# A change to a kernel

A Trainium2 kernel in Tile. Each change is traced through the code before it is run; then its result is given, and at the end why.

## The inputs

From the reference program:

~~~python
D_MODEL = 1024
BATCH = 1
SEQ = 512
DEPTH = 1
HEAD_DIM = 64
ROPE_DIM = HEAD_DIM // 4
ROPE_THETA = 500000.0
NORM_EPS = 1e-6
ATTN_SCALE = HEAD_DIM ** -0.5
NSA_HEADS = 8
NSA_GROUPS = 2
NSA_REP = NSA_HEADS // NSA_GROUPS
CMP_LEN = 32
CMP_STRIDE = 16
CMP_HIDDEN = 256
SEL_BLOCK = 64
SEL_TOPN = 8
WINDOW = 512
WIN_QBLOCK = 128
NSA_QCHUNK = 64
MOBA_HEADS = 8
MOBA_BLOCK = 256
MOBA_TOPK = 3
MOBA_QCHUNK = 16
PAD_MULT = 256
D_FF = ((-(-8 * D_MODEL // 3)) + 255) // 256 * 256
PLE_DIM = 256
IN_SPLITS = ((NSA_HEADS * HEAD_DIM,) + (NSA_GROUPS * HEAD_DIM,) * 6 + (3 * NSA_HEADS,)
             + (MOBA_HEADS * HEAD_DIM,) * 3 + (D_MODEL, D_MODEL))
IN_COLS = sum(IN_SPLITS)
IN_CUTS = tuple(int(c) for c in np.cumsum(IN_SPLITS)[:-1])
kernel_name = 'hybrid_nsa_moba_swiglu_ple'
_drawn_inputs = setup_inputs
def setup_inputs(seed: int = 0) -> dict:
    key = jax.random.key(seed)
    ks = jax.random.split(key, 25)
    def normal(k, shape, scale):
        return jax.random.normal(k, shape, jnp.float32) * scale
    def gain(k, n):
        return 1.0 + 0.1 * jax.random.normal(k, (DEPTH, n), jnp.float32)
    L, dh = DEPTH, HEAD_DIM
    nsa_w, moba_w = NSA_HEADS * dh, MOBA_HEADS * dh
    return {
        'x': normal(ks[0], (BATCH, SEQ, D_MODEL), 1.0),
        'p': normal(ks[1], (DEPTH, BATCH, SEQ, PLE_DIM), 1.0),
        'positions': jnp.tile(jnp.arange(SEQ, dtype=jnp.int32)[None, :], (BATCH, 1)),
        'g_mix': gain(ks[2], D_MODEL),
        'w_in': normal(ks[3], (L, D_MODEL, IN_COLS), D_MODEL ** -0.5),
        'nsa_q_gain': gain(ks[4], dh),
        'nsa_kc_gain': gain(ks[5], dh),
        'nsa_ks_gain': gain(ks[6], dh),
        'nsa_kw_gain': gain(ks[7], dh),
        'nsa_pe_k': normal(ks[8], (L, CMP_LEN, dh), 0.1),
        'nsa_pe_v': normal(ks[9], (L, CMP_LEN, dh), 0.1),
        'nsa_ck_w1': normal(ks[10], (L, CMP_LEN * dh, CMP_HIDDEN), (CMP_LEN * dh) ** -0.5),
        'nsa_ck_w2': normal(ks[11], (L, CMP_HIDDEN, dh), CMP_HIDDEN ** -0.5),
        'nsa_cv_w1': normal(ks[12], (L, CMP_LEN * dh, CMP_HIDDEN), (CMP_LEN * dh) ** -0.5),
        'nsa_cv_w2': normal(ks[13], (L, CMP_HIDDEN, dh), CMP_HIDDEN ** -0.5),
        'moba_q_gain': gain(ks[14], dh),
        'moba_k_gain': gain(ks[15], dh),
        'w_up_nsa': normal(ks[16], (L, nsa_w, D_MODEL), nsa_w ** -0.5),
        'w_up_moba': normal(ks[17], (L, moba_w, D_MODEL), moba_w ** -0.5),
        'w_out': normal(ks[18], (L, D_MODEL, D_MODEL), D_MODEL ** -0.5),
        'g_ffn': gain(ks[19], D_MODEL),
        'w_ffn_in': normal(ks[20], (L, D_MODEL, 2 * D_FF), D_MODEL ** -0.5),
        'w_ffn_out': normal(ks[21], (L, D_FF, D_MODEL), D_FF ** -0.5),
        'g_ple': gain(ks[22], D_MODEL),
        'w_ple_gate': normal(ks[23], (L, D_MODEL, D_MODEL), D_MODEL ** -0.5),
        'w_ple_proj': normal(ks[24], (L, PLE_DIM, D_MODEL), PLE_DIM ** -0.5),
    }
def setup_inputs(seed=0):
    import zlib
    import numpy as np
    out = dict(_drawn_inputs(seed))
    spreads = {}
    factors = {'nsa_q_gain': 7.878,
     'nsa_kc_gain': 8.0,
     'nsa_ks_gain': 8.0,
     'nsa_kw_gain': 8.0,
     'nsa_pe_k': 8.0,
     'nsa_pe_v': 4.021,
     'moba_q_gain': 7.311,
     'moba_k_gain': 7.804,
     'g_ple': 3.466}
    for name, (base, spread) in spreads.items():
        noise = np.random.default_rng([zlib.crc32(name.encode()), seed]).standard_normal(out[name].shape)
        drawn = base * np.exp(spread * noise) if base else spread * noise
        out[name] = __import__('jax').numpy.asarray(drawn.astype(out[name].dtype))
    for name, factor in factors.items():
        out[name] = (out[name] * factor).astype(out[name].dtype)
    return out
~~~

## The kernel

This version passes the check below. Parts that the changes do not touch are left out, as marked.

~~~python
from contextlib import ExitStack, nullcontext
import numpy as np
import concourse.bass as bass
import concourse.tile as tile
from concourse import mybir
from concourse._compat import with_exitstack
from concourse.masks import make_identity
F32 = mybir.dt.float32
F32R = mybir.dt.float32r
I32 = mybir.dt.int32
AF = mybir.ActivationFunctionType
OP = mybir.AluOpType
AX = mybir.AxisListType
PSUM = bass.MemoryType.PSUM
S = 512
D = 1024
KT = D // 128
QT = S // 128
DH = 64
DFF = 2816
NF = DFF // 128
PLAIN = 2
PHASE = 8
EPS = 1e-6
NCMP = 32
CH = 256
BIG = 1.0e30
WARM = 10
BIG_BUFS = 34
AHEAD = 7
FILL_RATE = (0.95, 0.65, 80)
BEFORE_UM = 3
BEGUN = 2
SCALE = "vvva"
OUT_ORDER = [[("11", 0), ("11", 1), ("t1", 0), ("t2", 0), ("t1", 1), ("t2", 1), ("21", 0), ("22", 0),
              ("t3", 0), ("t3", 1), ("21", 1), ("22", 1), ("t4", 0), ("t4", 1)],
             [("11", 0), ("t1", 0), ("21", 0), ("11", 1), ("t1", 1), ("t2", 0), ("t2", 1), ("21", 1),
              ("t3", 0), ("22", 0), ("22", 1), ("t3", 1), ("t4", 0), ("t4", 1)]]
TWO_SUMS = (3, 5, 7, 9, 11, 13, 15)
SEVEN = {"pg": ["11", "21", "t1", "t2", "t3", "22", "t4"],
         "wo": ["11", "t1", "t2", "21", "t3", "22", "t4"]}
INV_FREQ = [float.fromhex(v) for v in (
    "0x1.0000000000000p+0", "0x1.8d275e0000000p-3", "0x1.3411900000000p-5", "0x1.ddee9c0000000p-8",
    "0x1.72ba440000000p-10", "0x1.1f91f00000000p-12", "0x1.be21880000000p-15", "0x1.5a0f4e0000000p-17")]
def split_two_pi():
    from fractions import Fraction
    rest = Fraction(6283185307179586476925286766559, 10 ** 30)
    parts = []
    for _ in range(6):
        e = 0
        while rest * 2 ** e < 32:
            e += 1
        q = int(rest * 2 ** e)
        parts.append(float(Fraction(q, 2 ** e)))
        rest -= Fraction(q, 2 ** e)
    return parts
class Weights:
    def __init__(self, nc, pool, units):
        self.nc, self.pool, self.units = nc, pool, units
        self.raw, self.done, self.last, self.kept = {}, {}, None, {}
        self.n_raw = self.n_split = self.n_get = 0
        self.depth = 2
        self.between = self.more = None
    def load(self, upto):
        while self.n_raw < min(upto, len(self.units)):
            i = self.n_raw
            src, n, tag = self.units[i][1:]
            if tag != "wr" and self.more is None:
                return
            self.n_raw += 1
            if isinstance(src, str):
                continue
            pool, bufs = (self.pool if tag == "wr" else self.more), 3
            t = self.raw[i] = pool.tile([128, 1024], F32, name=f"wr{i}", tag=tag, bufs=bufs)
            if isinstance(src, tuple) and src[0] == "sum":
                src = self.added[src[0], src[1], src[3]][src[2]]
            if not isinstance(src, tuple) and len(src.shape) == 3:
                self.nc.sync.dma_start(t[:, :n].rearrange("p (q c) -> p q c", c=512), src.rearrange("q p c -> p q c"))
                continue
            if isinstance(src, tuple):
                for k, part in enumerate(src):
                    h = t[:, 512 * k:512 * k + 512]
                    if part is not None:
                        self.nc.sync.dma_start(h, self.added[part] if isinstance(part, tuple) else part)
                continue
            for a, b in self.pieces(i, n):
                (self.nc.sync if i else self.nc.scalar).dma_start(t[:, a:b], src[:, a:b])
    def pieces(self, i, n):
        return [(0, n // 2), (n // 2, n)] if i == 0 else [(0, n)]
    def halves(self, i, n):
        src = self.units[i][1]
        return [(0, 512), (512, 1024)] if isinstance(src, tuple) and src[0] != "sum" and n == 1024 else [(0, n)]
    def parts(self):
        i = self.n_split
        self.load(i + 1)
        self.n_split += 1
        key, src, n, tag = self.units[i]
        if isinstance(src, str):
            t, q = (self.kept[x] for x in src.split("+"))
            with self.tc.issue_after(self.low):
                self.nc.vector.tensor_add(t[:, :n], t[:, :n], q[:, :n])
        else:
            t = self.raw.pop(i)
        if key[0] == "fo" and not isinstance(src, str):
            self.kept[key[3]] = t
        if isinstance(src, tuple) and None in src:
            k = 512 * src.index(None)
            with self.tc.issue_after(self.low):
                self.nc.vector.tensor_add(t[:, k:k + 512], self.last[:, :512], self.last[:, 512:])
        self.last = t
        h = self.pool.tile([128, 1024], F32R, name=f"wh{i}", tag="wh", bufs=4)
        l = self.pool.tile([128, 1024], F32R, name=f"wl{i}", tag="wl", bufs=4)
        self.done[i] = (h, l)
        for a, b in self.pieces(i, n):
            for c, d in self.halves(i, n) if i else [(a, b)]:
                self.begun = self.nc.scalar.activation(h[:, c:d], t[:, c:d], AF.Copy).ins
            if i == a == 0:
                yield
            if self.between is not None and key[0] in ("ga", "um"):
                with self.tc.issue_after(self.between):
                    self.low = self.nc.gpsimd.tensor_tensor(l[:, a:b], t[:, a:b], h[:, a:b].bitcast(F32), op=OP.subtract).ins
            else:
                self.low = self.nc.vector.tensor_sub(l[:, a:b], t[:, a:b], h[:, a:b].bitcast(F32)).ins
            yield
    def split(self, upto):
        while self.n_split < min(upto, len(self.units)):
            run(self.parts())
    def ahead(self):
        self.split(self.n_get + 2)
    def get(self, key, more=True):
        i = self.n_get
        assert self.units[i][0] == key, (self.units[i][0], key)
        self.n_get += 1
        self.split(i + (self.depth if more else 1))
        self.load(i + AHEAD)
        return self.done.pop(i)
def run(gen):
    for _ in gen:
        pass
def weave(main, side, ratio=1.0, later=None, turn=0):
    acc, alive = 0.0, True
    for n, _ in enumerate(main):
        acc += ratio if later is None or n < turn else later
        while acc >= 1.0 and alive:
            acc -= 1.0
            try:
                next(side)
            except StopIteration:
                alive = False
# ... lines 150 to 152 left out
def delay(gen, n):
    for _ in range(n):
        yield
    yield from gen
def chain(*gens):
    for g in gens:
        yield from g
def ordered(pattern, **gens):
    for c in pattern:
        if c != ".":
            next(gens[c], None)
        yield
    for g in gens.values():
        run(g)
def steps(gen, n):
    for _ in range(n):
        next(gen, None)
class Slabs:
    def __init__(self, make, name, dt=F32R):
        self.make, self.name, self.dt, self.tiles = make, name, dt, {}
    def tile(self, i):
        if i not in self.tiles:
            self.tiles[i] = self.make(f"{self.name}{i}", self.dt)
        return self.tiles[i]
    def __getitem__(self, k):
        return self.tile(k // 2)[:, k % 2, :]
@with_exitstack
def hybrid_kernel(ctx: ExitStack, tc: tile.TileContext, a, out):
    nc = tc.nc
    cp = ctx.enter_context(tc.tile_pool(name="cp", bufs=1))
    big = ctx.enter_context(tc.tile_pool(name="big", bufs=BIG_BUFS))
    wp = ctx.enter_context(tc.tile_pool(name="wp", bufs=3))
    sp = ctx.enter_context(tc.tile_pool(name="sp", bufs=5))
    attention_only = ctx.enter_context(ExitStack())
    pp = attention_only.enter_context(tc.tile_pool(name="pp", bufs=3))
    ps = ctx.enter_context(tc.tile_pool(name="ps", bufs=1, space=PSUM))
    V, A, G, T = nc.vector, nc.scalar, nc.gpsimd, nc.tensor
    def t4(name, dt=F32R):
        return big.tile([128, 2, 512], dt, name=name, tag="t4")
    def flat(t):
        return t.rearrange("p a b -> p (a b)")
    def slabs(name, dt=F32R):
        return Slabs(t4, name, dt)
    def t2(name, dt=F32):
        return sp.tile([128, 512], dt, name=name, tag="t2")
    def t5(name, dt=F32):
        return pp.tile([128, 1280], dt, name=name, tag="t5")
    def bank(name, tag, dt=F32):
        return ps.tile([128, 512], dt, name=name, tag=tag, bufs=2)
    def four(name, tags):
        return [bank(f"{name}{t}", tags[t // 2]) for t in range(QT)]
    def small(name, shape, dt=F32, bufs=2):
        return sp.tile(shape, dt, name=name, tag=name.rstrip("0123456789_"), bufs=bufs)
    def mixed(*names):
        for i in range(4):
            for nm in names:
                yield (nm, i), a[nm][i], {"cb": 512, "cc": 560}.get(nm, 1024)
    units = [*mixed("qm")]
    units += [(("kvc", i), a["kvc"][i], 1024) for i in range(2)]
# ... lines 212 to 215 left out
    dram = ctx.enter_context(tc.tile_pool(name="dram", bufs=1, space=bass.MemoryType.DRAM))
    added = {}
    flat_ = lambda t: t.rearrange("m p k -> (m p k)")
    def adding_blocks(nm):
        w = a[nm]
        ts = {n: dram.tile([2, 128, 1024], F32, name=nm + n) for n in ("s1", "s3", "t2", "22")}
        for n, first, second in (("s1", w[1, 0], w[1, 1]), ("s3", w[1, 0], w[0, 0]), ("t2", ts["s1"], w[0, 0]),
                                 ("22", ts["t2"], w[0, 1])):
            added["sum", nm, n] = ts[n]
            G.dma_start(flat_(ts[n]), flat_(first), max_dma_last_dim=8192)
            yield
            G.dma_start(flat_(ts[n]), flat_(second), accum_op=OP.add, max_dma_last_dim=8192)
            yield
    def block_units(nm):
        direct = {"11": (0, 0), "21": (0, 1), "t4": (1, 1)}
        sums = {"t1": "s1", "t2": "t2", "t3": "s3", "22": "22"}
        for n, (name, p) in enumerate((name, p) for name in SEVEN[nm] for p in range(2)):
            src = a[nm][direct[name]][p] if name in direct else ("sum", nm, p, sums[name])
            yield (nm, name, p), src, 1024, "wx" if n % 2 else "wr"
    def adding(ph):
        def pair_of_sums(w, m, n, put):
            b = [[w[r, c, m:m + n] for c in range(2)] for r in range(2)]
            ts = [dram.tile([n, 128, w.shape[4]], F32, name=f"{w.tensor.name}{name}{m}") for name in ("s1", "s3")]
            for t, name in zip(ts, ("s1", "s3")):
                put(name, m, t)
                G.dma_start(flat_(t), flat_(b[1][0]), max_dma_last_dim=8192)
                yield
            for t, y in zip(ts, (b[1][1], b[0][0])):
                G.dma_start(flat_(t), flat_(y), accum_op=OP.add, max_dma_last_dim=8192)
                yield
        def put_fi(name, m, t):
            for i in range(t.shape[0]):
                added["fi", m + i, name] = t[i]
        def put_fo(name, m, t):
            added["sum", m // 4, name] = t
# ... lines 251 to 253 left out
    def adding_more(ph):
        m, n = 4 * ph, min(4, 11 - 4 * ph)
        ts = {k: dram.tile([n, 128, 512], F32, name=f"fo{k}{m}") for k in ("t2", "22")}
        for k, first, c in (("t2", added["sum", ph, "s1"], 0), ("22", ts["t2"], 1)):
            added["sum", ph, k] = ts[k]
            G.dma_start(flat_(ts[k]), flat_(first), max_dma_last_dim=8192)
            yield
            G.dma_start(flat_(ts[k]), flat_(a["fo"][0, c, m:m + n]), accum_op=OP.add, max_dma_last_dim=8192)
            yield
    def seven(key, w):
        n = ("fi", key[1] - PLAIN)
        a11, a12, a21, a22 = (w[r, c, n[1]] for r in range(2) for c in range(2))
        yield ((*key, 0), (a11, (*n, "s1")), 1024, "wr")
        yield ((*key, 1), (None, a12), 1024, "wx")
        yield ((*key, 2), ((*n, "s3"), None), 1024, "wr")
        yield ((*key, 3), a22, 512, "wx")
    def hidden_units(m0, m1):
        for m in range(m0, m1):
            if m < PLAIN:
                yield from (((("fi", m, i), a["fi"][2 * m + i], 1024)) for i in range(2))
            else:
                yield from seven(("fi", m), a["fi7"])
    def out_units(ph):
        for name, kp in OUT_ORDER[ph == 2]:
            pairs = slice(2 * kp, min(2 * kp + 2, (11 - 4 * ph)))
            n = 512 * (pairs.stop - pairs.start)
            w = lambda r, c: a["fo"][r, c, 4 * ph:][pairs]
            src = {"11": lambda: w(0, 0), "21": lambda: w(0, 1), "t4": lambda: w(1, 1),
                   "t1": lambda: ("sum", ph, pairs, "s1"), "t3": lambda: ("sum", ph, pairs, "s3"),
                   "t2": lambda: f"11{kp}+t1{kp}", "22": lambda: f"11{kp}+21{kp}"}[name]()
            if ph == 2 and name in ("t2", "22"):
                src = ("sum", ph, pairs, name)
            yield (("fo", ph, name, f"{name}{kp}"), src, n, "wx" if name == "11" or (ph, name, kp) in ((2, "21", 0), (2, "t2", 1), (2, "22", 1)) else "wr")
# ... lines 287 to 296 left out
    W = Weights(nc, wp, [u if len(u) == 4 else (*u, "wr") for u in units])
    W.added, W.tc = added, tc
    add = chain(adding_blocks("wo"), adding(0), adding(1), adding(2), adding_more(2), adding_blocks("pg"))
    W.load(1)
    warm = cp.tile([128, 1], F32, name="warm")
    V.memset(warm, 0.0)
    A.activation(warm, warm, AF.Sin)
    gv = cp.tile([128, 3, KT], F32, name="gv")
    xin = slabs("xin", F32)
    xh, xl = slabs("xh"), slabs("xl")
    def norm_split(src, gain, h, l):
        return (A.activation(h, src, AF.Copy, scale=gain).ins,
                V.scalar_tensor_tensor(l, src, gain, h.bitcast(F32), op0=OP.mult, op1=OP.subtract).ins)
    ones = cp.tile([128, 128], F32, name="ones")
# ... lines 311 to 320 left out
    pos_i = cp.tile([128, 5], I32, name="pos_i")
    nc.sync.dma_start(pos_i, a["pos"])
    first = W.parts()
    next(first)
    ahead = V.tensor_scalar(xh[0], xin[0], gv[:, 0, 0:1], None, op0=OP.mult).ins
    with tc.issue_after(ahead):
        next(first)
        low = V.scalar_tensor_tensor(xl[0], xin[0], gv[:, 0, 0:1], xh[0].bitcast(F32), op0=OP.mult, op1=OP.subtract).ins
    with tc.issue_after(low):
        next(first)
    for kt in range(1, KT):
        in_order = norm_split(xin[kt], gv[:, 0, kt:kt + 1], xh[kt], xl[kt])
    xn = [t4(f"xn{tt}", F32) for tt in range(QT)]
    sq = cp.tile([128, QT], F32, name="sq")
# ... lines 335 to 337 left out
    hg = cp.tile([128, 6, 16], F32, name="hg")
    nc.sync.dma_start(hg, a["hg"].rearrange("(o h) d -> o h d", o=1).broadcast_to([128, 6, 16]))
    kg = cp.tile([128, 6], F32, name="kg")
    nc.sync.dma_start(kg[0:64], a["hgT"])
    pe = cp.tile([128, 2, 2, 16], F32, name="pe")
    nc.sync.dma_start(pe, a["pe"])
    ident = cp.tile([128, 128], F32, name="ident")
    make_identity(nc, ident)
    identr = cp.tile([128, 128], F32R, name="identr")
    V.tensor_copy(identr, ident)
    half_neg = cp.tile([128, 32], F32, name="half_neg")
    V.memset(half_neg, -0.5)
    big_mask = pp.tile([128, 512], F32, name="big_mask", tag="big_mask", bufs=1)
# ... lines 351 to 353 left out
    cmp_one = cp.tile([128, 1, NCMP], F32, name="cmp_one")
    cmp_big = cp.tile([128, QT, NCMP], F32, name="cmp_big")
# ... lines 356 to 360 left out
    cs2 = cp.tile([128, 5, 16], F32, name="cs2")
    sn2 = cp.tile([128, 5, 16], F32, name="sn2")
# ... lines 363 to 386 left out
    def inverse_rms(sums, rn):
        V.tensor_scalar(rn, sums, 1.0 / D, EPS, op0=OP.mult, op1=OP.add)
        return G.tensor_tensor(rn, rn, half_neg[:, :rn.shape[1]], op=OP.pow).ins
    tables_after = []
    def rms_stats(name, sums):
        rn = cp.tile([128, QT], F32, name=name + "rn")
        tables_after.append(inverse_rms(sums, rn))
        rhn = cp.tile([128, QT], F32, name=name + "rh")
# ... lines 395 to 400 left out
        rb = pp.tile([128, 512], F32, name="rb", tag="rb", bufs=1)
        V.tensor_copy(rb, c)
        return rb, rn, rhn
    def natural(nm, n, banks):
        for u in range(4):
            wh, wl = W.get((nm, u))
            for tt in range(QT):
                sl = slice(tt * 128, (tt + 1) * 128)
# ... lines 409 to 418 left out
    def tmm(o, wh, wl, j, h, l, start, stop, skip=False):
        sl = slice(j * 128, (j + 1) * 128)
        with tc.issue_after(anchors[-1]) if anchors else nullcontext():
            T.matmul(o, wh[:, sl], h, start=start, stop=False, skip_group_check=skip)
            T.matmul(o, wh[:, sl], l, start=False, stop=False, skip_group_check=skip)
            return T.matmul(o, wl[:, sl], h, start=False, stop=stop, skip_group_check=skip).ins
    def ttile(key, o):
        wh, wl = W.get(key)
        for kt in range(KT):
            tmm(o, wh, wl, kt, xh[kt], xl[kt], kt == 0, kt == KT - 1)
            yield
    in_turn, squared, ropes = [], [], []
    def head_norm(srcs, nh, np_, groups, rn=None, tt0=0, tables=None, between=None):
# ... lines 432 to 459 left out
        def rope(g, t0):
# ... lines 461 to 470 left out
            if rn is not None:
                ropes.append(done)
                if len(ropes) > 4:
                    with tc.issue_after(done):
                        next(add)
        t0 = tt0
        rest = []
# ... lines 478 to 482 left out
    def split_turned(src, hl, gain):
        g = None if gain is None else gain[src[1]]
        x, hi, lo = src[0], hl[src[1]], hl[slice(64, 128) if src[1].start == 0 else slice(0, 64)]
        if g is None:
            A.activation(hi, x, AF.Copy)
            return V.tensor_sub(lo, x, hi.bitcast(F32)).ins
        A.activation(hi, x, AF.Copy, scale=g)
        return V.scalar_tensor_tensor(lo, x, g, hi.bitcast(F32), op0=OP.mult, op1=OP.subtract).ins
    def turned(parts, tag, dst, gain):
        b = bank("tb", tag)
        for t, x in enumerate(parts):
            T.transpose(b[:, tts(t)], x, ident)
        for i in range(2):
            half = slice(64 * i, 64 * i + 64)
            last = split_turned((b[half], half), dst[:, i], gain)
        return last
    swaps = {}
    def swap(src, name, queue):
        if name not in swaps:
            t = swaps[name] = t4("k2" + name)
            queue.dma_start(t[0:64].bitcast(F32), src[64:128].bitcast(F32))
            queue.dma_start(t[64:128].bitcast(F32), src[0:64].bitcast(F32))
    def put_v(src, rn, dst):
        v = src.rearrange("p (h d) -> p h d", d=DH)
        A.activation(dst[:, :, 0:DH], v, AF.Copy, scale=rn)
        V.scalar_tensor_tensor(dst[:, :, DH:128], v, rn, dst[:, :, 0:DH].bitcast(F32), op0=OP.mult, op1=OP.subtract)
    def norm_heads(nm, banks, tables, between=None):
        W.ahead()
        es = [t4(f"{nm}e{i}", F32) for i in range(2)]
        return es, head_norm(banks, 8, 128, es, rn0, 0, tables, between)
    def finish(rest):
        for f in rest:
            f()
            yield
    def heads(es, dst, tags, gain, after=None):
        for n in range(4):
            in_turn[:] = [turned([es[t // 2][:, t % 2, n * 128:(n + 1) * 128] for t in range(QT)],
                                 tags[n % len(tags)], dst.tile(n), gain)]
            if after:
                next(after)
            yield
    qm_b = four("qm", "ab")
    nat = natural("qm", 512, qm_b)
    steps(nat, 12)
    kgs = kg[0:64]
    for i, ks in ((0, (1, 2, 3)), (4, (5,))):
# ... lines 529 to 535 left out
    r20 = cp.tile([128, QT], F32, name="r20")
# ... lines 537 to 540 left out
    def gain_tables(i, t0=0, n=QT):
        c, s = (cp.tile([128, n, 16], F32, name=f"g{x}{i}") for x in "cs")
        for o, t, j in ((c, cs2, 0), (s[:, :, 0:8], sn2[:, :, 0:8], 8), (s[:, :, 8:16], sn2[:, :, 8:16], 0)):
            w = o.shape[2]
            with tc.issue_after(tables_after[0]):
                G.tensor_tensor(o, t[:, t0:t0 + n], hg[:, i, j:j + w].unsqueeze(1).to_broadcast([128, n, w]), op=OP.mult)
        tables[i] = c, s
    gain_tables(4)
    run(nat)
    QM, KM, QN = slabs("QM"), slabs("KM"), slabs("QN")
    XX = {}
    def in_order_of(f, *args, **kw):
        with tc.issue_after(in_turn[0]) if in_turn else nullcontext():
            in_turn[:] = [f(*args, **kw).ins]
# ... lines 555 to 573 left out
        for hf in range(2):
# ... lines 575 to 583 left out
    QM, KM, QN = slabs("QM"), slabs("KM"), slabs("QN")
    ck, cv = compress_in(0, "k"), compress_in(1, "v")
    def keys_begun():
        steps(ck, KT + 1 + BEGUN)
        return in_turn[0]
    qm_t, rest = norm_heads("qm", qm_b, tables[4], keys_begun)
    for i in (5, 2, 0, 3):
        gain_tables(i)
    gain_tables(1, 4, 1)
    steps(ck, 4 - BEGUN)
    steps(cv, KT + 1)
    GT = slabs("GT", F32)
    def gates(i0, i1, tag="a"):
        for i in range(i0, i1):
            o = bank("ga", tag)
            yield from ttile(("ga", i), o)
            z = GT[i]
            V.tensor_tensor(z, o, rb0, op=OP.mult)
            A.activation(z, z, AF.Tanh)
    KN = [t4(f"KN{i}") for i in range(2)]
    VNt = [t4(f"VN{i}") for i in range(2)]
    VN = [flat(t).rearrange("p (k g d) -> p k g d", k=QT, g=2) for t in VNt]
    ginv = cp.tile([128, QT, 24], F32, name="ginv")
# ... lines 607 to 620 left out
        def rest():
            split = head_norm([raw[:, tt] for tt in range(QT)], 2, 128, [e], rn0, 0, tables[gi])[0]
            yield
            split()
            yield
            turned([e[:, tt] for tt in range(QT)], tag, KN[i], kg[:, gi:gi + 1])
            yield
        return rest()
    hid = {}
    def hidden(nm, tag):
        o = bank(nm + "hid", tag)
        for u in range(4):
            wh, wl = W.get((nm + "1", u))
            for j in range(4):
                x = XX[nm][(4 * u + j) // 8][:, (4 * u + j) % 8]
                T.matmul(o[:, :CH], x, wh[:, j * CH:(j + 1) * CH], start=u + j == 0, stop=False)
                T.matmul(o[:, :CH], x, wl[:, j * CH:(j + 1) * CH], start=False, stop=u * j == 9)
                if j % 2:
                    yield
        tmp = t2("ht")[0:64, :CH]
        A.activation(tmp, o[64:128, :CH], AF.Copy)
        z = small("hz_", [64, CH])
        V.tensor_tensor(z, o[0:64, :CH], tmp, op=OP.add)
        A.activation(tmp, z, AF.Tanh, scale=0.5)
        V.scalar_tensor_tensor(z, tmp, 1.0, z, op0=OP.add, op1=OP.mult)
        hid[nm] = z
    KC = cp.tile([128, 2, 64], F32R, name="KC")
    KCv = KC.rearrange("p g (e c) -> p g e c", e=2)
    VC = flat(t4("VC")).rearrange("p (h d) -> p h d", d=128)
    MI = flat(t4("MI"))
# ... lines 651 to 697 left out
    PC = {}
# ... lines 699 to 738 left out
    def beside(nat, ahead, after, side, wait):
        side = delay(side, wait)
        for u in range(4):
            steps(ahead, 2 + u // 3)
            for _ in range(4):
                next(nat)
                next(side, None)
            steps(after, 2)
        run(chain(nat, after))
        return side
# ... lines 749 to 751 left out
    km_t, rest = norm_heads("km", km_b, tables[5])
    next(cv)
    cb_b = four("cb", "ab")
    run(beside(natural("cb", 256, cb_b), chain(), chain(), (f() for f in rest[:1]), 5))
# ... lines 756 to 764 left out
    for i in range(2):
        swap(KM.tile(i), f"M{i}", nc.sync)
    kn = kv_chunk(cc_b, 1, 3, "a")
    side = ordered("khkhchch.c......kss.ss.ss.s.s.ss.s", c=cmp_kv(1, "v", "a"), h=qn_h, k=kn, s=cmp_scores())
    def finish_head(pv, h, dst, ybuf):
        tmp = t2("yt")
        A.activation(tmp[0:64], pv[64:128], AF.Copy)
        if h % 2 == 0:
            ybuf[0] = t2("yf")
        y = ybuf[0]
        V.tensor_tensor(y[64 * (h % 2):64 * (h % 2) + 64], pv[0:64], tmp[0:64], op=OP.add)
        if h % 2:
            A.activation(dst[0][h // 2], y, AF.Copy)
            V.tensor_sub(dst[1][h // 2], y, dst[0][h // 2].bitcast(F32))
    P_OFF = [0, 128, 384, 768]
    def attention(jobs):
# ... lines 781 to 830 left out
        def apply(job, st, kb):
            if job["first"] and kb == 0:
                pv[0] = bank("pv", "v")
            o = pv[0][:, kb * 128:]
            cols = slice(st["off", kb], st["off", kb] + S - kb * 128)
            T.matmul(o, job["v"](kb), st.pop(("ph", kb))[:, cols], start=job["first"] and kb == 0, stop=False)
            if kb == 2 and job["last"] and job["cmp"] is not None:
                vc, pc = job["cmp"][0], PC[job["cmp"][1]]
                T.matmul(pv[0], vc, pc[:, 0, :], start=False, stop=False)
                T.matmul(pv[0], vc, pc[:, 1, :], start=False, stop=False)
            T.matmul(o, job["v"](kb), st.pop(("pl", kb))[:, cols], start=False, stop=job["last"] and kb == 2)
        def last_apply(x):
            apply(*x, 2)
            if x[0]["last"]:
                finish_head(pv[0], x[0]["h"], x[0]["dst"], ybuf)
        for i in range(len(jobs) + 2):
# ... lines 847 to 871 left out
            if prev:
# ... lines 873 to 878 left out
                if i < len(jobs) - 1:
                    with tc.issue_after(seen):
                        next(add)
                apply(*prev, 1)
                apply(*prev, 3)
# ... lines 884 to 886 left out
    YM, YN = [slabs("YMh"), slabs("YMl")], [slabs("YNh"), slabs("YNl")]
    def k_of(src, name, j):
        return lambda: swap(src(), name, A), lambda: (src()[:, j, :], swaps[name][:, j, :])
    jobs = []
    for h in range(8):
        i, hh = divmod(h, 4)
        prep, k = k_of(lambda h=h: KM.tile(h // 2), f"M{h // 2}", h % 2)
# ... lines 894 to 902 left out
    def up(nm, Y, done):
        for i in range(4):
            wh, wl = W.get((nm, i))
            os = []
            for j in range(2):
                o = bank(nm + "o", "a")
                os.append(o)
                for kt in range(4):
                    tmm(o, wh, wl, j * 4 + kt, Y[0][kt], Y[1][kt], kt == 0, kt == 3)
                    yield
                done(2 * i + j, o)
    def up_moba_done(o, b):
        t = GT[8 + o]
        V.scalar_tensor_tensor(t, t, 1.0, b, op0=OP.add, op1=OP.mult)
    VMt = [[t4(f"VM{i}{k}") for k in range(2)] for i in range(2)]
    VM = [[flat(VMt[i][k]).rearrange("p (k h d) -> p k h d", k=2, d=128) for k in range(2)] for i in range(2)]
# ... lines 919 to 921 left out
    for n in range(16):
        next(nat)
        next(side, None)
        if n >= 12:
            tt = n - 12
# ... lines 927 to 930 left out
    W.depth = 3
    steps(fill, 4)
    steps(att, 1)
    steps(fill, 4)
    run(weave(weave(att, fill, *FILL_RATE), side, 0.25))
    W.depth = 2
    attention_only.close()
    hp = ctx.enter_context(tc.tile_pool(name="hp", bufs=1))
    W.more = ctx.enter_context(tc.tile_pool(name="wx", bufs=1))
    class TokensSeven:
        def __init__(self, nm, upper, lower, place):
            self.nm, self.upper, self.lower, self.place = nm, upper, lower, place
            self.x, self.sums, self.banks, self.copied = {}, {}, {}, ()
        def split(self, name, p, src):
            t = t4(f"{self.nm}{name}{p}")
            h, l = (t[:, i].rearrange("p (k c) -> p k c", k=2) for i in range(2))
            self.high = A.activation(h, src, AF.Copy).ins
            self.low = V.tensor_sub(l, src, h.bitcast(F32)).ins
            self.x[name, p] = h, l
# ... lines 950 to 968 left out
        def products(self, name, turns=None):
# ... lines 970 to 973 left out
            def one(p, r, cols):
                o = os[r][:, cols]
                for k in range(2):
                    h, l = (t[:, k, 128 * r:128 * r + 128] for t in self.x[name, p])
                    w1, w2 = (w[:, 512 * k:512 * k + 512][:, cols] for w in ws[p])
                    with tc.issue_after(anchors[-1]) if anchors else nullcontext():
                        T.matmul(o, h, w1, start=name in ("11", "t1", "21") and p == k == 0, stop=False,
                                 skip_group_check=True)
                        T.matmul(o, h, w2, start=False, stop=False, skip_group_check=True)
                        ins = T.matmul(o, l, w1, start=False, stop=True, skip_group_check=True).ins
                anchors.append(ins)
            if turns:
                ws += [W.get((self.nm, name, p), more=False) for p in range(2)]
                for r, cols in turns:
                    for p in range(2):
# ... lines 989 to 991 left out
            for p in range(2):
                ws.append(W.get((self.nm, name, p), more=False))
                for r in range(2):
                    one(p, r, slice(0, 512))
# ... lines 996 to 1004 left out
    M7 = TokensSeven("wo", [GT.tile(p) for p in range(2)], [GT.tile(2 + p) for p in range(2)],
                     {"11": "s", "t2": "s", "t3": "s", "t4": "s", "t1": "v", "22": "v", "21": "a"})
    def up_nsa_done(o, b):
        t = GT[o]
        ins = V.scalar_tensor_tensor(t, t, 1.0, b, op0=OP.add, op1=OP.mult).ins
        G.dma_start(t, GT[8 + o], accum_op=OP.add)
        return ins
    def mixed_block(ins, *blocks):
        with tc.issue_after(ins), tc.issue_after(W.begun):
            for name, p in blocks:
                M7.block(name, (p,))
# ... lines 1016 to 1018 left out
    def split_embedding():
        A.activation(PIh, pin, AF.Copy)
        V.tensor_sub(PIl, pin, PIh.bitcast(F32))
    kept = dram.tile([4, 128, 1024], F32, name="kept")
    def half(i):
        return slice(i * CH, (i + 1) * CH)
    def tts(t):
        return slice(t * 128, (t + 1) * 128)
    X = [[t4(f"X{r}{i}", F32) for i in range(2)] for r in range(2)]
    def tokens(tt, i):
        return X[tt % 2][i][:, tt // 2]
# ... lines 1030 to 1033 left out
    for i in range(4):
        wh, wl = W.get(("un", i))
        os = [bank("uno", "ab"[j]) for j in range(2)]
        for kts in ((range(3), range(3, 4)) if i == 0 else (range(4),)):
# ... lines 1038 to 1049 left out
    def square_sums(name):
        parts = cp.tile([128, 2, QT], F32, name=name + "sq")
        total = cp.tile([128, QT], F32, name=name + "rn")
        def add(tt, i):
            return A.activation(t2("sqx"), tokens(tt, i), AF.Square, accum_out=parts[:, i, tt:tt + 1]).ins
        def inverse(t0, t1):
            r = total[:, t0:t1]
            V.tensor_add(r, parts[:, 0, t0:t1], parts[:, 1, t0:t1])
            inverse_rms(r, r)
            return r
        return add, inverse
    add_square, inverse_1 = square_sums("st1")
    Y = [None] * QT
    parts = {}
    def residual(name, r, o):
        tt, i, f = {"11": (r, 0, 0.5), "t1": (2 + r, 1, -0.5), "t2": (2 + r, 0, 0.5), "21": (r, 0, 0.5),
                    "t3": (2 + r, 1, -0.5), "22": (2 + r, 0, 0.5), "t4": (r, 1, -0.5)}[name]
        t = tokens(tt, i)
        if name in ("11", "t1", "t2"):
            if r == 0:
                parts[name] = t4(f"wo{name}c", F32)
            M7.copied = (A.activation(parts[name][:, r], o, AF.Copy, scale=f).ins,)
            G.dma_start(t, parts[name][:, r], accum_op=OP.add)
        else:
            V.scalar_tensor_tensor(t, o, f, t, op0=OP.mult, op1=OP.add)
            M7.squared = add_square(tt, i)
    def normed(hf):
        r = inverse_1(2 * hf, 2 * hf + 2)
        for tt in range(2 * hf, 2 * hf + 2):
            Y[tt] = t4(f"Y{tt}", F32)
        for i in range(2):
            for k in range(2):
                y, x = Y[2 * hf + k][:, i], tokens(2 * hf + k, i)
                if i:
                    M7.scaled = V.tensor_scalar(y, x, r[:, k:k + 1], None, op0=OP.mult).ins
                else:
                    A.activation(y, x, AF.Copy, scale=r[:, k:k + 1])
    xh, xl = slabs("x2h"), slabs("x2l")
    XF = [t4(f"XF{j}", F32) for j in range(4)]
    highs, lows, left = [], [], []
    def turned_half(hf):
# ... lines 1091 to 1098 left out
        def leave(j):
            for k in range(2):
                gain, x = gv[:, 1, 2 * j + k:2 * j + k + 1], XF[j][:, k, half(hf)]
                if k == 0:
                    left.append(A.activation(x, bs[j][:, half(k)], AF.Copy, scale=gain).ins)
                else:
                    left.append(V.tensor_scalar(x, bs[j][:, half(k)], gain, None, op0=OP.mult).ins)
        def split(j):
            x, h, l = (t[:, :, half(hf)] for t in (XF[j], xh.tile(j), xl.tile(j)))
            highs.append(A.activation(h, x, AF.Copy).ins)
            lows.append(V.tensor_sub(l, x, h.bitcast(F32)).ins)
        before = left[:]
        def ordered_leave(j):
            with ExitStack() as order:
                for x in before:
                    order.enter_context(tc.issue_after(x))
                leave(j)
# ... lines 1116 to 1121 left out
    def embedding():
        ws = [W.get(("pj", kt), more=False) for kt in range(2)]
        PP = slabs("PP", F32)
        for n in range(8):
# ... lines 1126 to 1135 left out
            if c:
                A.dma_start(kept[tt], flat(PP.tile(tt)))
# ... lines 1138 to 1141 left out
    def next_block(at):
        with tc.issue_after(W.begun), tc.issue_after(W.low), tc.issue_after(M7.low):
            for name, p in beside_.get(at, ()):
                with tc.issue_after(M7.low) if name == "t2" else nullcontext():
                    M7.block(name, (p,))
                if (name, p) == ("t2", 1):
                    M7.copied += (M7.high,)
                elif (name, p) == ("t3", 0):
                    parts["t3"] = M7.low
        if at == ("21", 0):
            M7.copied += (parts["t3"],)
# ... lines 1153 to 1163 left out
    other = embedding()
    steps(other, 2)
    first_half = turned_half(1)
    with tc.issue_after(first_half):
        steps(other, 3)
    with tc.issue_after(M7.scaled), tc.issue_after(M7.squared):
        W.split(W.n_get + 1)
# ... lines 1171 to 1175 left out
        def __init__(self, name):
            self.name, self.at = name, {}
        def sums(self, b11, b12, b21, b22, t1, t2, t4):
            V.tensor_sub(t1, b11, b12)
            V.tensor_sub(b12, b22, b12)
            V.scalar_tensor_tensor(t2, t1, -1.0, b22, op0=OP.mult, op1=OP.subtract)
            V.scalar_tensor_tensor(t4, t2, -1.0, b21, op0=OP.mult, op1=OP.subtract)
# ... lines 1183 to 1199 left out
    def seven(key, blocks):
        banks = [bank("sa", "a"), bank("sb", "b"), bank("sc", "s")]
        for u, hf, t, k, first, last in ((0, 0, "11", 0, True, False), (0, 1, "t1", 2, True, False),
# ... lines 1203 to 1205 left out
            if hf == 0:
                wh, wl = W.get((*key, u), more=False)
            o = banks[k][:, :CH]
            for j in range(4):
# ... lines 1210 to 1214 left out
    def hidden_plain(m, out):
        bg, bu = bank("fg", "a"), bank("fu", "b")
        w = [W.get(("fi", m, i)) for i in range(2)]
        for b, (wh, wl) in zip((bg, bu), w):
            for cols in (half(1), half(0)) if m == 0 and b is bg else (slice(0, 512),):
                for kt in range(KT):
                    ins = tmm(b[:, cols], wh, wl, kt, xh[kt][:, cols], xl[kt][:, cols], kt == 0, kt == KT - 1)
                if m == 0:
                    anchors.append(ins)
        zg = t2("zg")
        A.activation(zg, bg, AF.Silu)
        V.tensor_tensor(out, bu, zg, op=OP.mult)
    def hidden_seven(m, out):
        g, u = t2("zg"), t2("u")
        lo, hi, v, u = g[:, half(0)], g[:, half(1)], u[:, half(1)], u[:, half(0)]
        for t, o in seven(("fi", m), XB):
# ... lines 1231 to 1234 left out
            elif t == "t2":
                turned(A.activation(hi, o, AF.Copy).ins, m % PHASE == 0)
            elif t == "21":
                V.tensor_add(lo, lo, o)
            elif t == "t3":
                turned(A.activation(v, o, AF.Copy, scale=-1.0).ins)
                V.tensor_add(u, u, v)
            elif t == "22":
                V.tensor_add(hi, hi, o)
                A.activation(g, g, AF.Silu)
                multiplied.append(HI.tensor_tensor(out[:, half(1)], hi, u, op=OP.mult).ins)
            else:
                V.scalar_tensor_tensor(out[:, half(0)], o, -1.0, lo, op0=OP.mult, op1=OP.mult)
    XB = Blocks("xb")
    HB = [Blocks(f"h{ph}") for ph in range(3)]
    HI = G
    waiting, multiplied = [], []
    def turned(after, now=True):
        if waiting and now:
            with tc.issue_after(after):
                waiting.pop()()
    first_of_pair = None
    def summed_blocks(j):
        x, y = flat(XF[j]), flat(Y[j])
        b11, b12, b21, b22 = (x[:, half(i)] for i in range(4))
        t1, t2_, t3, t4_ = (y[:, half(i)] for i in range(4))
        with ExitStack() as order:
            for low in lows[-4:]:
                order.enter_context(tc.issue_after(low))
            V.tensor_sub(t1, b11, b12)
            V.tensor_sub(t3, b22, b12)
        V.scalar_tensor_tensor(t2_, t1, -1.0, b22, op0=OP.mult, op1=OP.subtract)
        V.scalar_tensor_tensor(t4_, t2_, -1.0, b21, op0=OP.mult, op1=OP.subtract)
        XB.split(j, (y, ("t1", "t2", "t3", "t4")))
        for name, kt, hf in (("11", 2 * j, 0), ("21", 2 * j + 1, 0), ("22", 2 * j + 1, 1)):
            XB.at[j, name] = xh[kt][:, half(hf)], xl[kt][:, half(hf)]
    def hidden(m):
        nonlocal first_of_pair
        make = hidden_plain if m < PLAIN else hidden_seven
        ph, (j, odd) = m // PHASE, divmod(m % PHASE, 2)
        if not odd:
            first_of_pair = hp.tile([128, 512], F32, name="hf")
            make(m, first_of_pair)
        else:
            f, g = first_of_pair, hp.tile([128, 5 * CH], F32, name="hg")
            make(m, g[:, :512])
            b = [g[:, half(i)] for i in range(5)]
            HB[ph].sums(f[:, half(0)], f[:, half(1)], b[0], b[1], b[2], b[3], b[4])
            parts = [(g[:, :1024], ("21", "22", "t1", "t2")), (f, ("11", "t3")), (b[4], ("t4",))]
            if m + 1 == NF:
                parts[:2] = parts[1::-1]
            turn = lambda: HB[ph].split(j, *parts)
            if m + 1 < PLAIN:
                turn()
            else:
                waiting.append(turn)
    def into(name, r, o):
        x11, x12, x21, x22 = X[r][0][:, 0], X[r][0][:, 1], X[r][1][:, 0], X[r][1][:, 1]
        to, op = {"11": (x11, OP.add), "t1": (x22, OP.subtract), "t2": (x12, OP.add), "21": (x11, OP.add),
                  "t3": (x22, OP.subtract), "22": (x12, OP.add), "t4": (x21, OP.subtract)}[name]
        if name == "11":
            c = t2("fc")
            A.activation(c, o, AF.Copy)
            o = c
        return V.tensor_tensor(to, to, o, op=op).ins
    def ffn_out(ph, between={}):
        groups = [[0, 1], [2, 3] if ph < 2 else [2]]
        place = {"11": "v", "t2": "v", "t3": "v", "t4": "v", "21": "b", "t1": "s", "22": "s"}
        banks = {}
        for name, kp in OUT_ORDER[ph == 2]:
            tag = place[name]
            if tag not in banks:
                banks[tag] = [bank(f"s{tag}{r}", tag) for r in range(2)]
            between.get((name, kp), lambda: None)()
            wh, wl = W.get(("fo", ph, name, f"{name}{kp}"), more=False)
            if ph == 2 and name == "t1":
                turned(W.begun)
            for r, o in enumerate(banks[tag]):
                for q, j in enumerate(groups[kp]):
                    h, l = (t[:, 128 * r:128 * r + 128] for t in HB[ph].at[j, name])
                    w1, w2 = (t[:, 512 * q:512 * q + 512] for t in (wh, wl))
                    with tc.issue_after(anchors[-1]):
                        T.matmul(o, h, w1, start=name in ("11", "t1", "21") and kp == q == 0, stop=False,
                                 skip_group_check=True)
                        T.matmul(o, h, w2, start=False, stop=False, skip_group_check=True)
                        ins = T.matmul(o, l, w1, start=False, stop=True, skip_group_check=True).ins
                anchors.append(ins)
                late = ph == 2 and (name, kp) == ("t3", 1)
                if r == 0 and not late:
                    W.split(W.n_get + 2)
                if kp == 1:
                    ins = into(name, r, o)
                if r == 1 and late:
                    with tc.issue_after(ins):
                        W.split(W.n_get + 2)
    m = 0
    for ph in range(2):
        n = PHASE * (ph + 1) + 1
        for m in range(m, n):
            hidden(m)
            if m == 0:
                for j in range(4):
                    summed_blocks(j)
            elif m >= PLAIN:
                with tc.issue_after(multiplied[-1]):
                    steps(add, 2 if m in TWO_SUMS else 1)
        ffn_out(ph)
        m = n
    for m in range(m, NF):
        hidden(m)
    PP = slabs("PQ", F32)
    add_square, inverse_2 = square_sums("st2")
    upper, lower = [], []
    P7 = TokensSeven("pg", upper, lower, {"11": "s", "t2": "s", "t3": "s", "t4": "s", "21": "b", "t1": "v", "22": "v"})
    def gain_in(o, b, kt):
        g = gv[:, 2, kt:kt + 1]
        A.activation(o, b, AF.Copy, scale=g)
    def turned_upper():
        for p in range(2):
            upper.append(t4(f"x3u{p}", F32))
            for k in range(2):
                kt = 2 * p + k
                b = bank("fob", "ab"[p])
                for tt in range(QT):
                    T.transpose(b[:, tts((tt + 2) % QT)], tokens(tt, 0)[:, tts(kt)], ident)
                gain_in(upper[p][:, k], b, kt)
            P7.block("11", (p,))
    def turned_lower(hf):
        for p in range(2):
            if hf == 0:
                lower.append(t4(f"x3l{p}", F32))
            b = bank("fob", "a")
            with tc.issue_after(anchors[-1]):
                for k in range(2):
                    for r in range(2):
                        ins = T.transpose(b[:, 256 * k + 128 * r:256 * k + 128 * r + 128],
                                          tokens(2 - 2 * hf + r, 1)[:, tts(2 * p + k)], ident).ins
            for k in range(2):
                gain_in(lower[p][:, k, half(hf)], b[:, half(k)], 4 + 2 * p + k)
        anchors.append(ins)
    ffn_out(2, {("t3", 1): turned_upper, ("t4", 1): lambda: (turned_lower(0), P7.block("21"))})
    rh2 = cp.tile([128, 2, QT], F32, name="st2rh")
    first_parts = {}
    def gated(tt, c, z, x, cols, sign, by_transfer=False):
        at = slice(512 * c + cols.start, 512 * c + cols.stop)
        A.activation(z, x, AF.Tanh, scale=rh2[:, sign, tt:tt + 1])
        V.scalar_tensor_tensor(z, z, 1.0, PP[2 * tt + c][:, cols], op0=OP.add, op1=OP.mult)
        if by_transfer:
            G.dma_start(tokens(tt, c), z, accum_op=OP.add)
            G.dma_start(out[tt][:, at], tokens(tt, c))
            return
        V.tensor_tensor(z, z, tokens(tt, c)[:, cols], op=OP.add)
        nc.sync.dma_start(out[tt][:, at], z)
    def ended(name, r, o, cols):
        if name in ("11", "t1", "t2"):
            if r == 0:
                first_parts[name] = t4(f"pg{name}c", F32)
            ins = A.activation(first_parts[name][:, r], o, AF.Copy).ins
            if name == "t2":
                P7.copied = (ins,)
        elif name == "t4":
            if name not in first_parts:
                first_parts[name] = t4("pgz", F32)
            gated(2 + r, 1, first_parts[name][:, r, cols], o[:, cols], cols, 1)
        else:
            first, tt, c, sign = {"21": ("11", 2 + r, 0, 0), "t3": ("t1", r, 1, 1), "22": ("t2", r, 0, 0)}[name]
            z = first_parts[first][:, r]
            V.tensor_add(z, z, o)
            gated(tt, c, z, z, cols, sign, name != "22")
    def embedded(hf):
        for i in range(2 * hf, 2 * hf + 2):
            nc.sync.dma_start(flat(PP.tile(i)), kept[i])
    def squares(*at):
        with tc.issue_after(W.begun), tc.issue_after(P7.high):
            for tt, i in at:
                add_square(tt, i)
    def scales(hf):
        with tc.issue_after(P7.low):
            r = inverse_2(2 * hf, 2 * hf + 2)
            for i, f in enumerate((0.5, -0.5)):
                V.tensor_scalar(rh2[:, i, 2 * hf:2 * hf + 2], r, f, None, op0=OP.mult)
    def beside_first():
        turned_lower(1)
        P7.block("t1")
        embedded(1)
    def normed(hf):
        squares(*((2 * hf + r, i) for i in range(2) for r in range(2)))
        scales(hf)
    def last_split():
        with tc.issue_after(P7.copied[0]):
            P7.block("t4")
    beside_ = {("11", 0): beside_first, ("11", 1): lambda: normed(1), ("21", 0): lambda: P7.block("t2"),
               ("21", 1): lambda: (normed(0), embedded(0)),
               ("t1", 0): lambda: P7.block("t3"), ("t2", 0): lambda: P7.block("22"),
               ("t3", 0): last_split}
    for name in SEVEN["pg"]:
        for e in P7.products(name, ((1, half(0)), (0, slice(0, 512)), (1, half(1))) if name == "t4" else None):
            if e is None:
                beside_.get((name, 0), lambda: None)()
            else:
                ended(name, *e)
        beside_.get((name, 1), lambda: None)()
def layout(i):
    f = lambda t: np.ascontiguousarray(t)
    c = f
    def nat(w):
        n = w.shape[1]
        return f(w.reshape(4, 2, 128, n).transpose(0, 2, 1, 3).reshape(4, 128, 2 * n))
    def nat2(w):
        return f(np.concatenate([nat(w[:, c:c + 512]) for c in (0, 512)]))
    def tra(w):
        k, m = w.shape
        return f(w.reshape(k // 128, 128, m // 128, 128).transpose(2, 1, 0, 3).reshape(m // 128, 128, k))
    def grp(t, n):
        m, p, k = t.shape
        return f(t.reshape(m // n, n, p, k).transpose(0, 2, 1, 3).reshape(m // n, p, n * k))
    def quarters(t):
        k = t.shape[-1] // 256
        t = t.reshape(*t.shape[:-1], k, 2, 128)
        return f(np.moveaxis(t, -2, -4).reshape(*t.shape[:-4], 2, 128, k * 128))
# ... lines 1455 to 1460 left out
    pos5 = np.concatenate([pos.reshape(QT, 128).T, np.tile(pos[cend], 4)[:, None]], axis=1)
    hg = np.concatenate([i[n] for n in ("nsa_q_gain", "nsa_kc_gain", "nsa_ks_gain", "nsa_kw_gain",
                                        "moba_q_gain", "moba_k_gain")], axis=0)
    def pet(p):
        t = p[0].reshape(16, 2, DH).transpose(2, 1, 0)
        return np.concatenate([t, t], axis=0)
# ... lines 1467 to 1495 left out
def kernel(**inputs):
    import concourse.bacc as bacc
    from concourse.bass_utils import run_bass_kernel_spmd
    arrays = layout({k: np.asarray(v) for k, v in inputs.items()})
    nc = bacc.Bacc("TRN2", target_bir_lowering=False, num_devices=1, dynamic_dma_scratch_size=1024)
    args = {k: nc.dram_tensor(k, v.shape, mybir.dt.from_np(v.dtype), kind="ExternalInput").ap()
            for k, v in arrays.items()}
    out = nc.dram_tensor("out", (QT, 128, D), F32, kind="ExternalOutput").ap()
    with tile.TileContext(nc, schedule_with_timeline_sim=True) as tc:
        hybrid_kernel(tc, args, out)
    r = run_bass_kernel_spmd(nc, [arrays], core_ids=[0])
    return r.results[0]["out"].reshape(1, S, D)
~~~

## The check

Each version is built for the chip and then run in the instruction-level simulator with its race detector on. The run must end, and the outputs must be finite and agree with the reference within bounds. A version can fail by a data race, a semaphore race, a deadlock, NaN or inf, wrong values, a read of memory that it has not written, or a refusal by the build. The simulator fills memory that was never written with NaN and refuses most reads of bytes that still belong to an earlier tile. Tile gives a tile its slot at its first write; tiles of one tag take their slots in the order in which the code first writes them, while other ready work may be reordered; a deadlock over slots is found when the kernel is built.

## Change 1, to the kernel above

~~~diff
--- before.py
+++ after.py
@@ -26,7 +26,7 @@
 CH = 256
 BIG = 1.0e30
 WARM = 10
-BIG_BUFS = 34
+BIG_BUFS = 32
 AHEAD = 7
 FILL_RATE = (0.95, 0.65, 80)
 BEFORE_UM = 3
~~~

### Trace

1. The diff has one hunk: `BIG_BUFS = 34` becomes 32. It sets `bufs` of pool `big`, whose printed tag is `"t4"`, tiles [128, 2, 512] of 4 bytes, 4 KiB per partition. PSUM banks, explicit semaphores, shapes, indices and the DRAM tiles keep their values. The slots fall from 34 to 32.

2. Can space be refused? The pool shrinks from 34 x 4 = 136 KiB to 128 KiB, and nothing else grows. No space fault follows.

3. Can values or ordering go wrong with fewer slots? A tile's slot is given at its first write, and a reused slot waits for the release of the earlier tile, which depends on all its accessors. No operand, engine or matmul flag changes. Reuse alone gives neither a race nor stale data. What is left is whether the number of tiles live together exceeds 32.

4. Live tiles at the start of attention. `xh, xl = slabs("xh"), slabs("xl")` with `self.tile(k // 2)` and KT = 8 give 4 + 4 = 8, still read by `ttile` for the gates. `heads` runs n = 0..3 with `dst.tile(n)`, so QM, KM and QN are 4 each, 12. `KN` is 2, `VNt` 2, `VMt` 4, VC and MI 1 each: 10. `swap(KM.tile(i), f"M{i}", nc.sync)` for i = 0, 1 adds 2. The sum is 8 + 12 + 10 + 2 = 32, before any GT slab, YM slab or PC tile. Are all of them live at once? QN and VC are written by `side`, and its interleaving and `cmp_scores` are partly left out, so this place is tight but not proved.

5. Feed-forward, phase 0. The loop is `n = PHASE * (ph + 1) + 1` = 9, so m = 0..8 run before `ffn_out(0)`. Residual X: `[[t4(f"X{r}{i}", F32) for i in range(2)] for r in range(2)]` is 4 tiles, read later by `into` and by the last stage. They stay live throughout.

6. Inputs of the hidden products. `xh, xl = slabs("x2h"), slabs("x2l")` are 8 tiles. `XB.at[j, name] = xh[kt][:, half(hf)], xl[kt][:, half(hf)]` keeps names 11, 21 and 22 inside them for j = 0..3, so all eight stay live until m = 21. Running total 12.

7. The sums of XB. `XB.split(j, (y, ("t1", "t2", "t3", "t4")))` takes 4 blocks of 256 columns, each with a high and a low: 4 x 2 x 256 = 2048 fp32 columns, 8 KiB, two t4 tiles per j. Four j give 8. Running total 20. The body of `split` is left out, but this data must exist for every later `hidden_seven`.

8. The HB blocks. Each odd m adds `parts = [(g[:, :1024], (...4 names)), (f, ("11", "t3")), (b[4], ("t4",))]`: seven blocks, 7 x 2 x 256 = 3584 columns, 14 KiB, which is 3.5 t4 tiles. First trip m = 1 is j = 0, a middle one m = 5 is j = 2, last m = 7 is j = 3. The j = 3 turn is appended to `waiting` and popped in m = 8 by `turned(..., m % PHASE == 0)`, before `ffn_out(0)`. Four pairs make 4 x 3.5 = 14 tiles. Total 20 + 14 = 34, exactly the old count.

9. Could HB tiles of small j be released before j = 3 is split? `ffn_out` reads `HB[ph].at[j, name]` for groups [0, 1] and [2, 3] only after m = 8, and its matmuls come after those of m = 8 in TensorE's order. The products of m = 8 read XB, and m = 9..21 still read XB and x2h/x2l. No release falls in between.

10. Could the single `t4` block lie outside `big`? A [128, 512] tile of tag `"t2"` has 5 slots, and holding four would leave one while `hidden_seven` holds both `zg` and `u`. An `hp` or other tile in an unseen line is possible. Then HB takes 12 in `big` and the total is 32, which just fits with XF and Y released. The layout inside `Blocks.split` is left out and stays unsettled.

11. How would a shortage show? The 33rd first write waits for a slot whose holder's last reader is in `ffn_out(0)` or a later `hidden`, and that reader waits for the same write. That is a cycle over slots, found at build.

12. Weighing: space, values and races close. Two separate phases count to 32 or more with further tiles still to come, and the second adds to 34 by data size. The forecast is a slot deadlock at build; the remaining doubt is the hidden placement of a few blocks.

Verdict before the run: it deadlocks (chance of passing: 10 in 100).

### Result

The version deadlocked.

~~~text
DeadlockException: Deadlock detected!
Tile h0321l_5863 (needed by I-5865, InstTensorTensor from kernel.py::1197) is waiting for a slot of tag 't4' of pool 'big' (bufs=32); all of that tag's slots are held by X00_4086, X01_4087, X10_4088, X11_4089, h0011_5068, h0021h_5064, h0021l_5065, h00t4_5071, h0111_5347, h0121h_5343, h0121l_5344, h0211_5623, h0221h_5619, h0221l_5620, h02t4_5626, h0321h_5862, x2h0_4662, x2h1_4668, x2h2_4674, x2h3_4678, x2l0_4663, x2l1_4669, x2l2_4675, x2l3_4679, xb0t1h_4870, xb0t1l_4871, xb1t1h_4878, xb1t1l_4879, xb2t1h_4886, xb2t1l_4887, xb3t1h_4894, xb3t1l_4895.
Tile wr123_6160 (needed by I-6161, InstDMACopy from kernel.py::87) is waiting for a slot of tag 'wx' of pool 'wx' (bufs=3); all of that tag's slots are held by wr106_5746, wr107_5782, wr121_6119.
Tile hf_5809 (needed by I-5922, InstTensorTensor from kernel.py::1245) is waiting for a slot of tag 'hf' (without tag= or offset=, a tile's tag is its name) of pool 'hp' (bufs=1); all of that tag's slots are held by hf_5531.
Tile wh111_6013 (needed by I-6015, InstActivation from kernel.py::116) is waiting for a slot of tag 'wh' of pool 'wp' (bufs=4); all of that tag's slots are held by wh107_5936, wh108_5951, wh109_5968, wh110_5994.
Tile wr116_6023 (needed by I-6024, InstDMACopy from kernel.py::78) is waiting for a slot of tag 'wr' of pool 'wp' (bufs=3); all of that tag's slots are held by wr112_5943, wr114_5986, wr115_6004.
If the tiles on a line above must be live at the same time, raise bufs= for their tag or give some of them another tag.
  line 1504, in kernel: with tile.TileContext(nc, schedule_with_timeline_sim=True) as tc:
~~~

## Trying a fix

Steps 8 and 11 found it. All 32 t4 slots are held and h0321l_5863 waits; it and the block for "11" and "t3" make 34. Two homes are missing. X10 and X11 live to the end, so the closed attention pool's space, already reused by `hp`, suits them.

~~~diff
--- before.py
+++ after.py
@@ -1025,5 +1025,6 @@
     def tts(t):
         return slice(t * 128, (t + 1) * 128)
-    X = [[t4(f"X{r}{i}", F32) for i in range(2)] for r in range(2)]
+    X = [[t4(f"X0{i}", F32) for i in range(2)],
+         [hp.tile([128, 2, 512], F32, name=f"X1{i}") for i in range(2)]]
     def tokens(tt, i):
         return X[tt % 2][i][:, tt // 2]
~~~

The peak in `big` falls from 34 to 32 in phases 0 and 1, while `BIG_BUFS = 32` stays. `hp` grows by 8 KiB, exactly what `big` gave up, so the later space total equals that of the passing kernel. X10 and X11 must now wait for the attention tiles beneath them, and a left-out line could make that wait circular. The last stage could also hide a tighter count, though it seems smaller. Both risks look modest. Chance of passing: 85 in 100.

The patched version passed the check.

The run confirms that 32 slots in `big` suffice once X10 and X11 live in `hp`, and that their wait for the space of the closed attention pool is not circular; the patched version was not run on a chip. It cures the fault for the check. It gives up the saving after attention, where `hp` takes the 8 KiB back. X00 and X01 would likely serve as well, but no run tried them.

## Why change 1 failed

A first write takes a slot or waits for a release, and a release waits for every accessor; this comes from the stated Tile rules. When every slot of the tag is held by a tile with an accessor ordered behind that same write, no order of instructions exists. Before the change, `BIG_BUFS = 34` equalled the feed-forward peak, with no slot to spare.

On a chip. The build stops while the instructions are being ordered, so no program exists and nothing reaches a chip.

The trace in hindsight. The forecast was right, by the right cause. Step 8 decided it, with step 9 on why nothing is released in between.

Steps 7, 8 and 10 rested on the left-out `Blocks.split`. Step 10's doubt, that the single `t4` block might lie outside `big`, is settled: the message lists such blocks among the holders of tag `t4`. Step 11 is too narrow for four of the holders: the X tiles have their last readers in the last stage, as step 5 says, and these too come behind the waiting write. Step 4's count of 32 in attention was not the place that stopped, and the patched version passes with 32 slots there.

To carry over. When a tag's `bufs` is lowered, count in each phase the tiles whose last reader lies beyond the next needed first write, by data size where the allocating body is hidden, and compare the peak with the new count.
